# A change to a kernel

A Trainium2 kernel in Tile. Each change is traced through the code before it is run; then its result is given, and at the end why.

## The inputs

From the reference program:

~~~python
D_MODEL = 1024
BATCH = 1
SEQ = 256
DEPTH = 2
CTX_LEN = 256
GRID_W = 64
N_MOD = 9
D_FF = 2816
NORM_EPS = 1e-6
RWKV_HEAD = 64
D_RWKV = 3 * D_MODEL // 4
RWKV_HEADS = D_RWKV // RWKV_HEAD
DECAY_RANK = 64
ICLR_RANK = 64
GATE_RANK = 128
DECAY_SCALE = 0.606531
GN_EPS = 64e-5
D_FOURIER = D_MODEL // 4
FOURIER_GROUPS = 4
FOURIER_GROUP = D_FOURIER // FOURIER_GROUPS
D_A_IN = 3 * D_RWKV + DECAY_RANK + ICLR_RANK + GATE_RANK
D_EVEN_IN = D_A_IN + D_FOURIER
D_MIX_EVEN = D_RWKV + D_FOURIER
D_CONV = 3 * D_MODEL // 4
CONV_WIDTH = 31
POOL_WIDTHS = (2, 4, 8, 16)
D_POOL = D_MODEL // 4
POOL_GROUP = D_POOL // len(POOL_WIDTHS)
D_ODD_IN = 2 * D_CONV + D_POOL
D_MIX_ODD = D_CONV + D_POOL
HEAD_DIM = 64
ATTN_GROUPS = ((128, 1), (512, 4), (2048, 16))
N_GROUPS = len(ATTN_GROUPS)
HEADS_PER_GROUP = 6
N_ATTN_HEADS = N_GROUPS * HEADS_PER_GROUP
ATTN_WIDTH = N_ATTN_HEADS * HEAD_DIM
ATTN_OUT_WIDTH = HEADS_PER_GROUP * HEAD_DIM
NUM_BUCKETS = 32
MAX_DISTANCE = 2048
def setup_inputs(seed=0):
    out = dict(first_inputs(seed))
    for name, value in second_inputs(seed + 1).items():
        if name != "x":
            out[name + "_2"] = value
    return out
def setup_inputs(seed=0):
    import zlib
    import numpy as np
    out = dict(_drawn_inputs(seed))
    spreads = {}
    factors = {'ctx': 3.959,
     'c_ctx': 5.756,
     'e_k_k': 7.526,
     'e_gn_w': 7.342,
     'e_gn_b': 28.0,
     'o_conv_b': 8.0,
     'o_cnorm_g': 6.131,
     'o_pool_scale': 4.365,
     'rel_bias_2': 8.0,
     'b_in_2': 8.0}
    for name, (base, spread) in spreads.items():
        noise = np.random.default_rng([zlib.crc32(name.encode()), seed]).standard_normal(out[name].shape)
        drawn = base * np.exp(spread * noise) if base else spread * noise
        out[name] = __import__('jax').numpy.asarray(drawn.astype(out[name].dtype))
    for name, factor in factors.items():
        out[name] = (out[name] * factor).astype(out[name].dtype)
    return out
~~~

## The kernel

This version passes the check below. Parts that the changes do not touch are left out, as marked.

~~~python
from collections import deque
from contextlib import ExitStack
from itertools import chain
import numpy as np
import concourse.bass as bass
import concourse.tile as tile
from concourse import mybir
F32 = mybir.dt.float32
F16 = mybir.dt.float16
AF = mybir.ActivationFunctionType
OP = mybir.AluOpType
AX = mybir.AxisListType
PSUM = bass.MemoryType.PSUM
P = 128
D = 1024
KD = D // P
S = 256
DFF = 2816
KF = DFF // P
SW = 64.0
ISW = 1.0 / SW
DECAY = 0.606531
CH = 64
ALPHA = 4 ** 0.25
def _buckets(dist):
    me = 16
    large = me + (np.log(np.maximum(dist, me) / me) / np.log(2048 / me) * 16).astype(np.int32)
    return np.where(dist < me, dist, np.minimum(large, 31)).astype(np.int32)
def shape_constants():
    f = np.float32
    out = {}
    ident = np.eye(P)
    blk = np.kron(np.eye(2), np.ones((64, 64)))
    t = np.arange(CH)
    mask = np.zeros((2, CH, 2 * CH))
# ... lines 36 to 38 left out
    mask = np.concatenate([np.tile(mask[d], (2, 1)) for d in range(2)], axis=1)
# ... lines 40 to 72 left out
class Unit:
    def __init__(self, kind, src, k0, nk, cols, tag=None):
        self.kind, self.src, self.k0, self.nk, self.cols, self.tag = kind, src, k0, nk, cols, tag
        self.w = sum(w for _, w in cols)
        self.stage = self.t16 = None
    def hi(self, k, c, w=P):
        return self.t16[:, 0, k * self.w + c : k * self.w + c + w]
    def lo(self, k, c, w=P):
        return self.t16[:, 1, k * self.w + c : k * self.w + c + w]
class Weights:
    def __init__(self, nc, pool, plan, ns, nw, size=2048, ada=None):
        self.nc, self.pool, self.plan, self.ns, self.nw, self.size, self.ada = nc, pool, plan, ns, nw, size, ada
        self.loaded = self.ready = self.taken = 0
        self.open16 = 0
        self.released = [False] * len(plan)
        self.free = 0
    def _load(self):
        u = self.plan[self.loaded]
        u.stage = self.pool.tile([P, self.size], F32, tag="stage", name=f"stage{self.loaded}", bufs=self.ns)
        view = u.stage[:, : u.nk * u.w].rearrange("p (k w) -> p k w", k=u.nk)
        o = 0
        for c0, w in u.cols:
            src = u.src[u.k0 * P : (u.k0 + u.nk) * P, c0 : c0 + w].rearrange("(k p) w -> p k w", p=P)
            self.nc.sync.dma_start(view[:, :, o : o + w], src)
            o += w
        self.loaded += 1
    def _release(self, i):
        self.released[i] = True
        while self.free < len(self.plan) and self.released[self.free]:
            self.free += 1
    def _split(self, i):
        u = self.plan[i]
        n = u.nk * u.w
        u.t16 = self.pool.tile([P, 2, self.size], F16, tag="w16", name=f"w16_{i}", bufs=self.nw)
        self.nc.scalar.activation(u.t16[:, 0, :n], u.stage[:, :n], AF.Copy, scale=SW)
        self.nc.vector.scalar_tensor_tensor(
            u.t16[:, 1, :n], u.stage[:, :n], SW, u.t16[:, 0, :n], op0=OP.mult, op1=OP.subtract
        )
        self.open16 += 1
        self._release(i)
    def loads(self):
        while self.loaded < len(self.plan) and self.loaded - self.free < self.ns:
            self._load()
    def pump(self):
# ... lines 117 to 128 left out
    def take(self, tag=None):
        while self.plan[self.taken].kind in "ar":
            self.ada(self)
        return self.take_any(tag)
    def take_any(self, tag=None):
        if self.ready <= self.taken:
            self.pump()
        u = self.plan[self.taken]
        assert tag is None or u.tag == tag, (u.tag, tag)
        assert self.ready > self.taken
        self.taken += 1
        return u
    def done(self, *us):
        for u in us:
            if u.kind == "r":
                self._release(self.plan.index(u))
            else:
                self.open16 -= 1
        self.pump()
def units_k(src, nk, c0, w, tag, step=8):
    return [Unit("w", src, k, min(step, nk - k), [(c0, w)], tag) for k in range(0, nk, step)]
def ffn_units(gu, down, tag, gate=None, up=None):
    out = []
    for j in range(KF // 2):
        if gate is None:
            out.append(Unit("w", gu, 0, KD, [(256 * j, 256)], tag + "g"))
            out.append(Unit("w", gu, 0, KD, [(DFF + 256 * j, 256)], tag + "u"))
        else:
            out.append(Unit("w", gate, 0, KD, [(256 * j, 256)], tag + "g"))
            out.append(Unit("w", up, 0, KD, [(256 * j, 256)], tag + "u"))
    for j in range(4):
        out += units_k(down, KF, 256 * j, 256, tag + "d")
    return out
class list_steps:
    def __init__(self, gen, weight=None):
        self.gen, self.left, self.at = iter(gen), True, 0
    def step(self):
        self.at += 1
        if next(self.gen, StopIteration) is StopIteration:
            self.left = False
class Program:
    def __init__(self, tc, ins, out, stop=None):
        self.tc, self.nc, self.ins, self.out, self.stop = tc, tc.nc, ins, out, stop
        self.n = 0
    def mm(self, out, lhsT, rhs, start=False, stop=True):
        self.nc.tensor.matmul(out, lhsT, rhs, start=start, stop=stop, skip_group_check=True)
    def tr(self, out, in_, k=P):
        self.nc.tensor.matmul(out, in_, self.ident[:k, :k], start=True, stop=True, is_transpose=True, skip_group_check=True)
    def name(self, s):
        self.n += 1
        return f"{s}_{self.n}"
    def bank(self, tag="g", shape=(P, 512)):
        return self.psum.tile(list(shape), F32, tag=tag, name=self.name(tag), bufs=self.banks[tag])
    def tmp(self, shape, tag, dt=F32, bufs=2):
        return self.work.tile(list(shape), dt, tag=tag, name=self.name(tag), bufs=bufs)
    def mm3(self, out, wh, wl, xh, xl, start, stop):
        self.mm(out, wh, xh, start, False)
        self.mm(out, wh, xl, False, False)
        self.mm(out, wl, xh, False, stop)
    def load_vectors(self, items):
        nc, rows, place = self.nc, [], {}
        for key, ap, n in items:
# ... lines 191 to 193 left out
        self.vec = self.const.tile([P, total], F32, name="vec")
        at = 0
        flat = []
        for key, ap, n in items:
            flat.append((at, ap, n))
            at += n
        for b in range(0, total, P):
            e = min(b + P, total)
            st = self.load.tile([P, P], F32, tag="vrow", name=self.name("vrow"), bufs=2)
# ... lines 203 to 209 left out
        self.place = place
    def v(self, key, i=0, n=None):
        a, m = self.place[key]
        n = m - i if n is None else n
        return self.vec[:, a + i : a + i + n]
    def summed(self, bank, start=True, direct=0, T=S, n=KD, ones=None):
        ones = self.ones if ones is None else ones
        state = {"i": 0, "x": None, "start": start}
        def add(x):
            i = state["i"]
            state["i"] += 1
            if i < n - direct:
                if state["x"] is not None:
                    acc = self.tmp([P, T], "acc", bufs=2) if i == 1 else state["x"]
                    self.nc.gpsimd.tensor_tensor(acc, state["x"], x, op=OP.add)
                    x = acc
                state["x"] = x
                if i < n - direct - 1:
                    return
            self.mm(bank, ones, x, state["start"], i == n - 1)
            state["start"] = False
        return add
    def square(self, x, T, tag="sq", bufs=2):
        sq = self.tmp([P, T], tag, bufs=bufs)
        self.nc.scalar.activation(sq, x, AF.Square)
        return sq
    def warm_ln(self):
        d = self.tmp([P, 1], "dummy", bufs=2)
        self.nc.scalar.activation(d, self.eps6, AF.Ln, bias=self.eps6)
    def rstd(self, stat, T, eps, tag="rstd"):
        r = self.tmp([P, T], tag, bufs=2)
        self.nc.scalar.activation(r, stat, AF.Ln, bias=eps)
        self.nc.scalar.activation(r, r, AF.Exp, scale=-0.5)
        return r
    def split(self, hi, lo, x, hi_on="act"):
        if hi_on == "act":
            self.nc.scalar.activation(hi, x, AF.Copy)
        else:
            self.nc.vector.tensor_copy(hi, x)
        self.nc.vector.tensor_tensor(lo, x, hi, op=OP.subtract)
    def split_sum(self, hi, lo, x, b):
        self.nc.scalar.activation(hi, x, AF.Identity, bias=b)
        self.nc.vector.scalar_tensor_tensor(lo, x, b, hi, op0=OP.add, op1=OP.subtract)
    def ada_step(self, W):
        nc = self.nc
        u = W.take_any()
        l, a, kt = u.tag
# ... lines 257 to 259 left out
        ps = self.ada_bank
# ... lines 261 to 268 left out
        if kt == KD - 1:
            R = 32 * ng
# ... lines 271 to 285 left out
    def mod(self, l, k, which):
        return self.M[l][:, 8 * k : 8 * k + 8, which]
    def norm_scale(self, l, k, which, gkey, gi):
        t = self.small.tile([P, KD], F32, name=self.name("gs"))
        self.nc.vector.scalar_tensor_tensor(t, self.mod(l, k, which), 1.0, self.v(gkey, gi, KD), op0=OP.add, op1=OP.mult)
        return t
    def gate(self, l, k, which, f):
        t = self.small.tile([P, KD], F32, name=self.name("gate"))
        self.nc.vector.tensor_scalar(t, self.mod(l, k, which), f, None, op0=OP.mult)
        return t
    def modulated(self, kt, segs, rstd, y):
        nc = self.nc
        yh, yl = y
        for h, c0, gs, sh in segs:
            r = rstd[:, c0 : c0 + S]
            xn = self.tmp([P, S], "xn", bufs=3)
            nc.vector.scalar_tensor_tensor(xn, h[:, kt, :], gs[:, kt : kt + 1], r, op0=OP.mult, op1=OP.mult)
            self.split_sum(yh[:, kt, c0 : c0 + S], yl[:, kt, c0 : c0 + S], xn, sh[:, kt : kt + 1])
    def gate_up(self, W, T, y, hid, prep=None, tick=None):
# ... lines 305 to 307 left out
        two = T == S
        for j in range(KF // 2):
# ... lines 310 to 317 left out
            def ev(b, first):
                if two:
                    sg = self.hidden_pool.tile([P, 512], F32, tag="silu", name=self.name("silu"), bufs=2)
                    nc.scalar.activation(sg, bg, AF.Silu, scale=ISW)
                    h = self.hidden_pool.tile([P, 512], F32, tag="hid", name=self.name("hid"), bufs=2)
# ... lines 323 to 325 left out
                else:
                    sg = self.hidden_pool.tile([P, 512], F32, tag="silu", name=self.name("silu"), bufs=2)
                    nc.scalar.activation(sg, bs[2 * b], AF.Silu, scale=ISW)
                    h = self.hidden_pool.tile([P, 512], F32, tag="hid", name=self.name("hid"), bufs=2)
# ... lines 330 to 342 left out
            else:
# ... lines 344 to 351 left out
                if two:
                    ev(0, True)
            W.done(ug, uu)
    def project(self, W, T, x, nk, nblk, evac, tick=None, prep=None):
        xh, xl = x
        two = T == S
        for j in range(nblk):
            b = [self.bank()] if two else [self.bank(), self.bank()]
            k0 = 0
            while k0 < nk:
                u = W.take()
                for kt in range(u.nk):
                    if prep is not None and j == 0:
                        prep(k0 + kt)
                    for m in range(2):
                        o = b[0][:, m * S : m * S + S] if two else b[m]
                        self.mm3(o, u.hi(kt, m * P), u.lo(kt, m * P), xh[:, k0 + kt, :], xl[:, k0 + kt, :],
                                 k0 + kt == 0 and (m == 0 or not two), k0 + kt == nk - 1)
                k0 += u.nk
                if k0 < nk:
                    W.done(u)
                if tick:
                    tick()
            for m in range(2):
                evac(2 * j + m, b[0][:, m * S : m * S + S] if two else b[m])
            W.done(u)
    def run(self):
        nc, tc, ins = self.nc, self.tc, self.ins
        with ExitStack() as es:
            self.const = es.enter_context(tc.tile_pool(name="const", bufs=1))
            self.small = es.enter_context(tc.tile_pool(name="small", bufs=1))
            self.M = [self.const.tile([P, 72, 2], F32, name=f"M{l}") for l in range(2)]
            self.Hl = self.const.tile([P, KD, S], F32, name="Hl")
            self.ones = self.const.tile([P, P], F32, name="ones")
            self.ident = self.const.tile([P, P], F32, name="ident")
            self.eps6 = self.const.tile([P, 1], F32, name="eps6")
            nc.vector.memset(self.ones, 1.0 / D)
            nc.vector.memset(self.eps6, 1e-6)
            nc.sync.dma_start(self.ident, ins["k_a"][:, 0:P])
            self.rst = self.const.tile([P, S], F32, name="rst")
            if self.stop == "quick":
                nc.sync.dma_start(self.Hl, ins["quick"].rearrange("(k p) t -> p k t", p=P))
                self.rest()
                return self.output()
            with ExitStack() as es2:
                ypool = es2.enter_context(tc.tile_pool(name="y0", bufs=1))
                self.y0 = (ypool.tile([P, KD, 512], F16, name="y0h"), ypool.tile([P, KD, 512], F16, name="y0l"))
                self.first()
                if self.stop == "first":
                    return self.output()
                self.even()
            if self.stop != "even":
                self.rest()
            self.output()
    def first(self):
        nc, tc, ins = self.nc, self.tc, self.ins
        with ExitStack() as es:
            self.psum = es.enter_context(tc.tile_pool(name="ps1", bufs=1, space=PSUM))
            self.banks = {"g": 4, "m": 4}
            self.work = es.enter_context(tc.tile_pool(name="w1", bufs=2))
            hc = es.enter_context(tc.tile_pool(name="hc", bufs=1))
            Hc = hc.tile([P, KD, S], F32, name="Hc")
            self.cpad = hc.tile([P, KD, 32], F16, name="cpad")
            ring = es.enter_context(tc.tile_pool(name="ring1", bufs=1))
# ... lines 416 to 431 left out
            W = Weights(nc, ring, plan, 4, 4, ada=self.ada_step)
            nb = {"n": 0}
            with tc.tile_pool(name="xin", bufs=1) as xin:
                self.load = xin
                xt = {}
                for which, src in (("x", ins["x"]), ("c", ins["ctx"])):
                    for t in range(2):
                        xt[which, t] = xin.tile([P, D], F32, name=f"x{which}{t}")
                        nc.sync.dma_start(xt[which, t], src[0, t * P : (t + 1) * P, :])
                ct = xin.tile([16, P], F32, name="ct")
# ... lines 442 to 456 left out
                cs = xin.tile([16, P], F32, name="cs")
# ... lines 458 to 461 left out
                self.craw = xin.tile([P, KD, 32], F32, name="craw")
                nc.vector.memset(self.craw, 0.0)
                cv = xin.tile([P, KD, 2], F32, name="cv")
# ... lines 465 to 493 left out
            hidp = es.enter_context(tc.tile_pool(name="hid1", bufs=1))
            self.hidden_pool = hidp
            hid = (hidp.tile([P, KF, 512], F16, name="hh0"), hidp.tile([P, KF, 512], F16, name="hl0"))
# ... lines 497 to 502 left out
            self.warm_ln()
            def evac(m, ps):
                for v, H in enumerate((self.Hl, Hc)):
                    nc.vector.scalar_tensor_tensor(H[:, m, :], ps[:, v * S : v * S + S], gt[v][:, m : m + 1], H[:, m, :],
                                                   op0=OP.mult, op1=OP.add)
                sq = self.tmp([P, 512], "sq", bufs=2)
                nc.scalar.activation(sq[:, :S], self.Hl[:, m, :], AF.Square)
                nc.scalar.activation(sq[:, S:], Hc[:, m, :], AF.Square)
                add(sq)
# ... lines 512 to 520 left out
    def even(self):
        nc, tc, ins = self.nc, self.tc, self.ins
        with ExitStack() as es:
            ev = es.enter_context(tc.tile_pool(name="ev", bufs=1))
            self.work = es.enter_context(tc.tile_pool(name="w2", bufs=2))
            self.psum = es.enter_context(tc.tile_pool(name="ps2", bufs=1, space=PSUM))
            self.banks = {"g": 2, "m": 2, "n": 2, "w": 2}
            t = lambda shape, name, dt=F32: ev.tile(list(shape), dt, name=name)
            E = self.E = {}
# ... lines 530 to 550 left out
            for z in E["zpad"]:
                nc.gpsimd.memset(z, 0.0)
            E["N"], E["T"] = t([P, 16, 48], "N"), t([P, 1024], "T")
            second = t([P, 1], "second")
            nc.vector.tensor_reduce(second, self.ident.rearrange("p (a b c) -> p a b c", a=4, b=2)[:, :, 1, :], axis=AX.XY, op=OP.add)
            E["second"] = second
            E["S"] = t([P, 6, 2, P], "Sbd")
            nc.gpsimd.memset(E["S"], 0.0)
            E["zi"] = 0
            w = ins["e_w_in"][0]
            halves = lambda src, cols, tag: [Unit("w", src, k, 4, cols, tag) for k in (0, 4)]
            plan = halves(w, [(2304, 256)], "wag") + halves(w, [(2560, 256)], "u")
            for f in range(6):
# ... lines 564 to 569 left out
            ring = es.enter_context(tc.tile_pool(name="ring2", bufs=1))
            W = self.W = Weights(nc, ring, plan, 2, 2, size=1024)
# ... lines 572 to 580 left out
            self.warm_ln()
            def evac(m, ps):
                nc.vector.scalar_tensor_tensor(self.Hl[:, m, :], ps, gt[:, m : m + 1], self.Hl[:, m, :], op0=OP.mult, op1=OP.add)
                add(self.square(self.Hl[:, m, :], S, "R", 2))
# ... lines 585 to 587 left out
            def part(u, k, c, j, m):
                kt = u.k0 + k
                self.mm3(banks[j][:, m * S : m * S + S], u.hi(k, c), u.lo(k, c), oh[:, kt, :], ol[:, kt, :], kt == 0 and m == 0, kt == 5)
# ... lines 591 to 607 left out
            nc.scalar.activation(self.rst, self.rst, AF.Exp, scale=-0.5)
    def zshift(self, ps, ns, blk, out):
        nc, E = self.nc, self.E
        z = E["zpad"][E["zi"] % 2]
        E["zi"] += 1
        p3 = ps.rearrange("p (s t) -> p s t", t=S)
        nc.scalar.activation(z[:, :ns, 1 : S + 1], p3, AF.Copy, scale=E["hm"][:, blk : blk + 1])
        o3 = out.rearrange("p (s t) -> p s t", t=S)
        nc.gpsimd.tensor_tensor(o3, z[:, :ns, 0:S], z[:, :ns, 2 : S + 2], op=OP.add)
        nc.vector.scalar_tensor_tensor(o3, p3, E["om"][:, blk : blk + 1], o3, op0=OP.mult, op1=OP.add)
    def block(self, us, c, T, ps, first=True):
        yh, yl = self.y0
        for kt in range(KD):
            u, k = us[kt // 4], kt % 4
            self.mm3(ps[:, :T], u.hi(k, c), u.lo(k, c), yh[:, kt, :T], yl[:, kt, :T], first and kt == 0, kt == KD - 1)
    def even_gates(self, W):
        nc, E = self.nc, self.E
# ... lines 625 to 635 left out
    def ev_tile(self, shape, name, dt=F32):
        return self.work.tile(list(shape), dt, tag=name, name=name, bufs=1)
    def wkv_prepare(self, f, W):
        nc, E = self.nc, self.E
# ... lines 640 to 670 left out
        vb = self.bank()
# ... lines 672 to 677 left out
        nc.scalar.activation(sq, k, AF.Square, scale=kkc)
        nb = self.bank("m")
        self.mm(nb, E["blk"], sq, True, True)
        nc.vector.tensor_scalar(sq, nb, 1e-24, None, op0=OP.max)
        nc.scalar.activation(sq, sq, AF.Ln, scale=float(2.0**20))
        nc.scalar.activation(sq, sq, AF.Exp, scale=-0.5, bias=E["b10"])
        kk = self.tmp([P, 512], "kk", bufs=1)
        nc.vector.scalar_tensor_tensor(kk, k, kkc, sq, op0=OP.mult, op1=OP.mult)
        KR = self.tmp([P, 2, 768], "KR", bufs=3)
        KBT = self.tmp([P, 2, 2, 4, 2, CH], "KBT", bufs=1)
        PC = self.tmp([P, 8, 2], "PC")
        kds = []
        k3, kk3 = k.rearrange("p (s t) -> p s t", t=S), kk.rearrange("p (s t) -> p s t", t=S)
        for d in range(2):
            rv = (lambda x: x) if d == 0 else (lambda x: x[:, :, ::-1])
            s, a = sig[d], aa[d]
            for q in range(2):
# ... lines 695 to 736 left out
    def wkv_inverse(self, f):
        nc, E = self.nc, self.E
        KR = E["KR", f]
        KBT, v = E.pop(("keys", f))
        vr = self.tmp([P, 512], "kk", bufs=1)
        nc.gpsimd.tensor_copy(vr.rearrange("p (s t) -> p s t", t=S)[:, :, ::-1], v.rearrange("p (s t) -> p s t", t=S))
        SC, SR = self.tmp([P, 32, CH], "SC"), self.tmp([P, 16, CH], "SR")
        N, T = E["N"], E["T"]
        E["chunks", f] = SC, SR
        for q in (1, 0):
            for d in range(2):
                for x in range(2):
                    b = self.bank("m")
                    rows = slice(64 * x, 64 * x + 64)
                    kr = KR[rows, d, :].rearrange("p (a m) -> p a m", a=3)
                    for c in range(4):
                        if q == 0:
                            rhs = kr[:, 0:3:2, c * CH : c * CH + CH]
                        else:
                            rhs = KR[rows, d, S + c * CH : S + c * CH + 2 * CH]
                        self.mm(b[:, c * P : c * P + P], KBT[rows, d, q, c].rearrange("p a s -> p (a s)"), rhs, c == 0, c == 3)
                    u0 = ((q * 2 + d) * 2 + x) * 4
                    b3 = b.rearrange("p (c m) -> p c m", c=4)
                    for w in range(2 - q):
                        dst = SR[:, u0 : u0 + 4, :] if w else SC[:, u0 : u0 + 4, :]
                        m = E["mask"][:, d, w * CH : w * CH + CH].unsqueeze(1).to_broadcast([P, 4, CH])
                        nc.vector.tensor_tensor(dst, b3[:, :, w * CH : w * CH + CH], m, op=OP.mult)
        self.wkv_tokens(f, KBT, v, vr)
        half = lambda h: slice(64 + 32 * h, 96 + 32 * h)
        quarter = lambda h, g: slice(64 * h + 32 * g, 64 * h + 32 * g + 32)
        square = lambda h, g: SC[half(h), :, 32 * h + 16 * g : 32 * h + 16 * g + 16].rearrange("p u t -> p t u")
        for h in range(2):
            for g in range(2):
# ... lines 770 to 815 left out
    def wkv_tokens(self, f, KBT, v, vr):
        nc = self.nc
        KB = self.tmp([P, 2048], "KB").rearrange("p (d q c m) -> p d q c m", d=2, q=2, c=4)
        VU = self.tmp([P, 2, 2, 4, P], "VU")
        self.E["tokens", f] = KB, VU
        for d in range(2):
            for q in (1, 0):
                b = self.bank("m")
                for c in range(4):
                    self.tr(b[:, c * P : c * P + P], KBT[:, d, q, c].rearrange("p a s -> p (a s)"))
                nc.scalar.copy(KB[:, d, q].rearrange("p c m -> p (c m)"), b)
        for d in range(2):
            src = vr if d else v
            b = self.bank("m")
            for q in range(2):
                for h in range(2):
                    self.tr(b[:, (2 * q + h) * P : (2 * q + h + 1) * P], src[:, q * S + h * P : q * S + h * P + P])
            for h in range(2):
                nc.scalar.copy(VU[0:64, d].rearrange("p q (e h) m -> p (q e) h m", h=2)[:, :, h, :],
                               b[64 * h : 64 * h + 64, :].rearrange("p (e m) -> p e m", e=4))
    def wkv_apply(self, f):
        nc, E = self.nc, self.E
        (SC, SR), (KB, VU), St = E.pop(("chunks", f)), E.pop(("tokens", f)), E["S"]
        KR, PC, bon = E["KR", f], E["PC", f], E["bon", f]
        lo = slice(64, 128)
        at = (0, 1, 0, 2, 3, 4, 5)
        uix = lambda q, d, x, c: ((q * 2 + d) * 2 + x) * 4 + c
        for n in range(8):
            q, c = (1, n) if n < 4 else (0, n - 4)
            b = self.bank("w")
            for d in range(2):
                if n:
                    self.mm(b[lo, d * P : d * P + P], KR[:, d, q * S + c * CH : q * S + c * CH + CH], St[:, at[n - 1], d, :], d == 0, False)
                for x in range(2):
                    self.mm(b[lo, d * P + x * CH : d * P + x * CH + CH], SC[0:64, uix(q, d, x, c), 0:64],
                            VU[0:64, d, q, c, x * CH : x * CH + CH], n == 0 and d == 0 and x == 0, True)
            if 0 < n < 7:
                old = self.tmp([P, 2, CH], "st")
                for x in range(2):
                    rows = slice(64 * x, 64 * x + 64)
                    nc.gpsimd.tensor_tensor(old[rows], St[rows, at[n - 1], :, x * CH : x * CH + CH],
                                            PC[rows, n, :].unsqueeze(2).to_broadcast([64, 2, CH]), op=OP.mult)
            R = self.tmp([P, 256], "R")
            nc.scalar.copy(R[lo], b[lo, 0:256])
            for d in range(2):
                for x in range(2):
                    o = d * P + x * CH
                    self.mm(b[lo, 256 + o : 256 + o + CH], SC[lo, uix(q, d, x, c), :], R[lo, o : o + CH], d == 0 and x == 0, True)
            nc.scalar.copy(VU[lo, :, q, c, :], b[lo, 256:512].rearrange("p (d m) -> p d m", d=2))
            if n == 7:
                break
            for x in range(2):
                for d in range(2):
                    self.mm(b[64 * x : 64 * x + 64, d * CH : d * CH + CH], KB[:, d, q, c, x * CH : x * CH + CH],
                            VU[:, d, q, c, x * CH : x * CH + CH], d == 0, True)
            for d in range(2):
                for x in range(2):
                    rows = slice(64 * x, 64 * x + 64)
                    new, ps, pc = St[rows, at[n], d, x * CH : x * CH + CH], b[rows, d * CH : d * CH + CH], PC[rows, n, d : d + 1]
                    if n == 0:
                        nc.vector.tensor_scalar(new, ps, pc, None, op0=OP.mult)
                    else:
                        nc.vector.scalar_tensor_tensor(new, ps, pc, old[rows, d, :], op0=OP.mult, op1=OP.add)
        yb = self.bank("w")
        for cn in range(4):
            tt, hh = cn // 2, cn % 2
            rows = slice(64 * hh, 64 * hh + 64)
            o = tt * P
            for d in range(2):
# ... lines 885 to 893 left out
        yc = self.tmp([P, 4, 64], "yc", bufs=1)
        nc.vector.tensor_tensor(yc, y4, mu.unsqueeze(2).to_broadcast([P, 4, 64]), op=OP.subtract)
        sq = self.tmp([P, 4, 64], "of", bufs=1)
        nc.scalar.activation(sq, yc, AF.Square)
        var = self.tmp([P, 4], "var")
        nc.vector.tensor_reduce(var, sq, axis=AX.X, op=OP.add)
        nc.scalar.activation(var, var, AF.Ln, scale=1.0 / 64, bias=E["gne"])
        nc.scalar.activation(var, var, AF.Exp, scale=-0.5)
        nc.vector.tensor_tensor(yc, yc, var.unsqueeze(2).to_broadcast([P, 4, 64]), op=OP.mult)
        tb = self.bank("w")
        for t in range(2):
            self.tr(tb[:, t * P : t * P + P], yc[:, 2 * t : 2 * t + 2, :].rearrange("p h i -> p (h i)"))
        self.mm(tb[:, S:], E["gup", f], E["sg"], False, True)
        of = self.tmp([P, S], "of", bufs=1)
        nc.vector.scalar_tensor_tensor(of, tb[:, :S], self.v("e_gn_w", f, 1), bon, op0=OP.mult, op1=OP.add)
# ... lines 909 to 911 left out
        nc, E = self.nc, self.E
# ... lines 913 to 919 left out
        nc.scalar.activation(uT, ub, AF.Copy, scale=ISW)
# ... lines 921 to 935 left out
    def accumulate(self, stat, gt):
        nc = self.nc
        add = self.summed(stat[:, :S], direct=1)
        def evac(m, ps):
            nc.vector.scalar_tensor_tensor(self.Hl[:, m, :], ps, gt[:, m : m + 1], self.Hl[:, m, :], op0=OP.mult, op1=OP.add)
            add(self.square(self.Hl[:, m, :], S))
        return evac
    def half_ffn(self, W, l, k, gi, rst, y):
        with self.tc.tile_pool(name=self.name("hid"), bufs=1) as hp:
            self.hidden_pool = hp
            hid = (hp.tile([P, KF, S], F16, name=self.name("hh")), hp.tile([P, KF, S], F16, name=self.name("hl")))
            gs = self.norm_scale(l, k + 1, 0, "norm_g", 8 * gi)
            gt = self.gate(l, k + 2, 0, 0.5 * ISW)
            segs = [(self.Hl, 0, gs, self.mod(l, k, 0))]
            self.gate_up(W, S, y, hid, prep=lambda kt: self.modulated(kt, segs, rst, y))
            stat = self.bank("m")
            self.warm_ln()
            self.project(W, S, hid, KF, 4, self.accumulate(stat, gt))
            return self.rstd(stat[:, :S], S, self.eps6)
    def middle(self, W, y):
# ... lines 956 to 958 left out
        with self.tc.tile_pool(name="odd", bufs=1) as op:
# ... lines 960 to 967 left out
    CONV = ((0, "gpsimd"), (0, "vector"), (0, "vector"), (16, "gpsimd"), (16, "vector"), (31, None))
    ORDER = (0, 1, 2, 3, 5, 4)
    def taps(self, op):
        nc, ins = self.nc, self.ins
        cr = op.tile([31, 768], F32, name="convr")
        nc.scalar.dma_start(cr, ins["o_conv_w"][0])
        cw = op.tile([P, 6, 31], F32, name="convw")
# ... lines 975 to 978 left out
        id16 = op.tile([P, P], F16, name="ident16")
        nc.gpsimd.tensor_copy(id16, self.ident)
        diag = {}
        for f, (n, _) in enumerate(self.CONV):
            if n == 0:
                continue
            w, wh = op.tile([P, 3, 31], F32, name=f"cws{f}"), op.tile([P, 31], F16, name=f"cwh{f}")
# ... lines 986 to 989 left out
            diag[f] = op.tile([P, 2, n, P], F16, name=f"diag{f}")
# ... lines 991 to 994 left out
    def odd(self, W, y, rst, op, taps):
        nc, tc, ins = self.nc, self.tc, self.ins
        yh, yl = y
        cw, diag = taps
        t = lambda shape, name, dt=F32: op.tile(list(shape), dt, name=name)
# ... lines 1000 to 1011 left out
        stat = self.bank("m")
        for f in range(6):
# ... lines 1014 to 1021 left out
            sg = op.tile([P, S], F32, tag="sg", name=self.name("sg"), bufs=2)
# ... lines 1023 to 1029 left out
        nc.scalar.activation(q, bk, AF.Copy, scale=ISW)
# ... lines 1031 to 1040 left out
        for a in range(2):
# ... lines 1042 to 1045 left out
            pf = op.tile([P, S], F32, tag="sg", name=self.name("sg"), bufs=2)
            nc.scalar.activation(pf, b2[:, :S], AF.Copy, scale=self.v("o_pool_scale", a, 1))
            self.split(mix[0][:, 6 + a, :], mix[1][:, 6 + a, :], pf)
        for f in sorted(range(6), key=lambda f: -self.CONV[f][0]):
# ... lines 1050 to 1063 left out
            else:
                nc.scalar.activation(acc[:, f, :], up[:, f, n : n + S], AF.Identity, scale=cw[:, f, n : n + 1], bias=self.v("o_conv_b", f, 1))
                for k in range(n + 1, 31):
                    tap = op.tile([P, S], F32, tag="tap", name=self.name("tap"), bufs=3)
# ... lines 1068 to 1071 left out
        add = self.summed(stat[:, :S], direct=6, n=6, ones=ones)
        for f in self.ORDER:
            add(self.square(acc[:, f, :], S))
        r = self.rstd(stat[:, :S], S, self.eps6)
        def prep(kt):
            if kt >= 6:
                return
            xn = self.tmp([P, S], "xn", bufs=3)
            nc.vector.tensor_tensor(xn, acc[:, kt, :], r, op=OP.mult)
            nc.scalar.activation(xn, xn, AF.Silu, scale=self.v("o_cnorm_g", kt, 1))
            self.split(mix[0][:, kt, :], mix[1][:, kt, :], xn)
        stat2 = self.bank("m")
        gt = self.gate(1, 5, 0, ISW)
        self.project(W, S, mix, KD, 4, self.accumulate(stat2, gt), prep=prep)
        return self.rstd(stat2[:, :S], S, self.eps6)
    def tokmajor(self, u, c0, w, bank, y):
        yh, yl = y
        for tt in range(2):
            o = bank[:, tt * w : tt * w + w]
            for kt in range(KD):
                tk = slice(tt * P, tt * P + P)
                self.mm(o, yh[:, kt, tk], u.hi(kt, c0, w), tt == 0 and kt == 0, False)
                self.mm(o, yh[:, kt, tk], u.lo(kt, c0, w), False, False)
                self.mm(o, yl[:, kt, tk], u.hi(kt, c0, w), False, kt == KD - 1)
    def final_norm(self, rst, y):
        nc = self.nc
        for kt in range(KD):
            h = self.Hl[:, kt, :]
            nc.vector.scalar_tensor_tensor(h, h, self.v("final_g", kt, 1), rst, op0=OP.mult, op1=OP.mult)
            self.split(y[0][:, kt, :], y[1][:, kt, :], h)
    def residual(self, stat):
        nc = self.nc
        sums, squares = self.summed(stat[:, S:], direct=1), self.summed(stat[:, :S], False, direct=1)
        def evac(m, ps):
            x = self.Hl[:, m, :]
            nc.vector.scalar_tensor_tensor(x, x, SW * ALPHA, ps, op0=OP.mult, op1=OP.add)
            sums(x)
            squares(self.square(x, S))
        return evac
    def layer_norm(self, stat, gkey, bkey, l):
        nc = self.nc
        mean = stat[:, S:]
        var = self.tmp([P, S], "var", bufs=1)
        nc.scalar.activation(var, mean, AF.Square)
        nc.vector.scalar_tensor_tensor(var, var, -1.0, stat[:, :S], op0=OP.mult, op1=OP.add)
        nc.vector.tensor_scalar(var, var, 0.0, None, op0=OP.max)
        r = self.rstd(var, S, self.epsln)
        def prep(kt, y):
            x = self.Hl[:, kt, :]
            g, b = self.v(gkey, 8 * l + kt, 1), self.v(bkey, 8 * l + kt, 1)
            xn = self.tmp([P, S], "xn", bufs=3)
            nc.vector.tensor_tensor(xn, x, mean, op=OP.subtract)
            nc.vector.scalar_tensor_tensor(xn, xn, g, r, op0=OP.mult, op1=OP.mult)
            if y is not None:
                self.split_sum(y[0][:, kt, :], y[1][:, kt, :], xn, b)
            (nc.vector if y is None else nc.gpsimd).tensor_scalar(x, xn, b, None, op0=OP.add)
        return prep
    def bias_tables(self, pool):
        nc, ins = self.nc, self.ins
        with self.tc.tile_pool(name="bt", bufs=1) as bt:
            oh = bt.tile([32, 3, 384], F32, name="onehot")
            ma = bt.tile([6, 3, 384], F32, name="maskadd")
            rb = bt.tile([32, 18], F32, name="relb")
# ... lines 1135 to 1137 left out
            vec = bt.tile([6, 3, 384], F32, name="bvec")
# ... lines 1139 to 1142 left out
            d = nc.dram_tensor("bias_by_distance", (6, 3, 384), F32, kind="Internal").ap()
            nc.scalar.dma_start(d, vec)
            B = pool.tile([P, 6, 3, S], F32, name="biasT")
# ... lines 1146 to 1150 left out
    def second(self, W, y, rst):
        nc, tc, ins = self.nc, self.tc, self.ins
        with ExitStack() as es:
            c2 = es.enter_context(tc.tile_pool(name="c2", bufs=1))
            self.epsln = c2.tile([P, 1], F32, name="epsln")
            nc.vector.memset(self.epsln, 1e-5 * SW * SW)
            self.epsgn = c2.tile([P, 1], F32, name="epsgn")
# ... lines 1158 to 1160 left out
            for l in range(2):
                with tc.tile_pool(name=f"mix{l}", bufs=1) as mp:
# ... lines 1163 to 1168 left out
                with tc.tile_pool(name=f"ff{l}", bufs=1) as hp:
                    self.hidden_pool = hp
                    hid = (hp.tile([P, KF, S], F16, name=f"hh2{l}"), hp.tile([P, KF, S], F16, name=f"hl2{l}"))
# ... lines 1172 to 1180 left out
    def hybrid(self, W, l, y, mp):
        nc, tc, ins = self.nc, self.tc, self.ins
        t = lambda shape, name, dt=F32: mp.tile(list(shape), dt, name=f"{name}{l}")
        tmp = lambda shape, tag, dt=F32, bufs=2: mp.tile(list(shape), dt, tag=tag, name=self.name(tag), bufs=bufs)
# ... lines 1185 to 1191 left out
        nc.vector.tensor_scalar(bq, self.v("b_in_2", 91 * l, 9), 0.125, None, op0=OP.mult)
        bias = lambda blk: self.v("b_in_2", 91 * l + blk, 1)
# ... lines 1194 to 1197 left out
        def tick(n=1):
            for _ in range(n):
                if side:
                    if next(side[0], StopIteration) is StopIteration:
                        side.popleft()
        def blocks(u, bank):
            for m in range(2):
                for kt in range(KD):
                    self.mm3(bank[:, m * S : m * S + S], u.hi(kt, m * P), u.lo(kt, m * P), yh[:, kt, :], yl[:, kt, :],
                             kt == 0 and m == 0, kt == KD - 1)
                    if kt == 3:
                        tick()
                tick()
        def vbias(runs):
            w = sum(n for _, n in runs)
            vb = tmp([P, 512], "vb", bufs=1)[:, :w]
            o = 0
            for c, n in runs:
                nc.gpsimd.dma_start(vb[:, o : o + n], ins["b_in_2"][l : l + 1, c : c + n].to_broadcast([P, n]))
                o += n
            return vb
        back = lambda x: x.rearrange("p (a t) -> p a t", a=2)[:, :, ::-1]
        def attn_in(p):
            q, k, v = tmp([P, 3, S], "aq"), tmp([P, 3, S], "ak"), tmp([P, 2, 384], "av")
# ... lines 1222 to 1392 left out
        stat = self.bank("m")
# ... lines 1394 to 1396 left out
    def rest(self):
        nc, tc, ins = self.nc, self.tc, self.ins
        with ExitStack() as es:
            self.psum = es.enter_context(tc.tile_pool(name="ps3", bufs=1, space=PSUM))
            self.banks = {"g": 3, "m": 2, "s": 1, "o": 1}
            self.work = es.enter_context(tc.tile_pool(name="w3", bufs=2))
            yp = es.enter_context(tc.tile_pool(name="y3", bufs=1))
            y = (yp.tile([P, KD, S], F16, name="yh"), yp.tile([P, KD, S], F16, name="yl"))
# ... lines 1405 to 1413 left out
                def au(p):
                    r = [Unit("w", w, 0, KD, [(384 * g + P * p, P), (1152 + 384 * g + P * p, P)], "qk") for g in range(3)]
                    r.append(Unit("w", w, 0, KD, [(2304 + P * p, P), (2304 + 384 + P * p, P)], "av"))
                    r.append(Unit("w", w, 0, KD, [(2304 + 768 + P * p, P)], "av"))
                    return r
                def ru(h):
                    r = [Unit("w", w, 0, KD, [(3456 + 256 * h, 256)], "r"), Unit("w", w, 0, KD, [(4480 + 256 * h, 256)], "r")]
                    r += [Unit("w", w, 0, KD, [(5504 + 512 * h + 256 * i, 256)], "rv") for i in range(2)]
                    r += [Unit("w", w, 0, KD, [(7552 + 512 * h + 256 * i, 256)], "rg") for i in range(2)]
                    return r
# ... lines 1424 to 1430 left out
            ring = es.enter_context(tc.tile_pool(name="ring3", bufs=1))
            W = Weights(nc, ring, plan, 3, 4)
# ... lines 1433 to 1437 left out
    def output(self):
        nc = self.nc
        with self.tc.tile_pool(name="outp", bufs=1) as pool, self.tc.tile_pool(name="ops", bufs=2, space=PSUM) as ps:
            for t in range(2):
                st = pool.tile([P, D], F32, name=f"out{t}")
                for q in range(2):
                    b = ps.tile([P, 512], F32, tag="d", name=self.name("d"))
                    for k in range(4):
                        self.tr(b[:, k * P : (k + 1) * P], self.Hl[:, 4 * q + k, t * P : (t + 1) * P])
                    nc.vector.tensor_copy(st[:, q * 512 : (q + 1) * 512], b)
                nc.sync.dma_start(self.out[0, t * P : (t + 1) * P, :], st)
_SHAPE = (1, S, D)
def build(inputs, stop=None):
# ... lines 1451 to 1455 left out
    for name, a in every.items():
        a = np.ascontiguousarray(a)
        arrays[f"in_{name}"] = a
        aps[name] = nc.dram_tensor(f"in_{name}", a.shape, mybir.dt.from_np(a.dtype), kind="ExternalInput").ap()
    out = nc.dram_tensor("out_0", _SHAPE, F32, kind="ExternalOutput").ap()
# ... lines 1461 to 1464 left out
def kernel(**inputs):
    from concourse.bass_utils import run_bass_kernel_spmd
    nc, arrays = build({k: np.asarray(v) for k, v in inputs.items()})
    r = run_bass_kernel_spmd(nc, [arrays], core_ids=[0])
    return r.results[0]["out_0"]
~~~

## The check

Each version is built for the chip and then run in the instruction-level simulator with its race detector on. The run must end, and the outputs must be finite and agree with the reference within bounds. A version can fail by a data race, a semaphore race, a deadlock, NaN or inf, wrong values, a read of memory that it has not written, or a refusal by the build. The simulator fills memory that was never written with NaN and refuses most reads of bytes that still belong to an earlier tile. Tile gives a tile its slot at its first write; tiles of one tag take their slots in the order in which the code first writes them, while other ready work may be reordered; a deadlock over slots is found when the kernel is built.

## Change 1, to the kernel above

~~~diff
--- before.py
+++ after.py
@@ -356,24 +356,27 @@
         xh, xl = x
         two = T == S
         for j in range(nblk):
-            b = [self.bank()] if two else [self.bank(), self.bank()]
+            apart = not two or j == nblk - 1
+            b = [self.bank(), self.bank()] if apart else [self.bank()]
             k0 = 0
             while k0 < nk:
                 u = W.take()
-                for kt in range(u.nk):
-                    if prep is not None and j == 0:
+                order = [(kt, m) for kt in range(u.nk) for m in range(2)]
+                if two and apart and k0 + u.nk == nk:
+                    order.sort(key=lambda x: x[1])
+                for kt, m in order:
+                    if prep is not None and j == 0 and m == 0:
                         prep(k0 + kt)
-                    for m in range(2):
-                        o = b[0][:, m * S : m * S + S] if two else b[m]
-                        self.mm3(o, u.hi(kt, m * P), u.lo(kt, m * P), xh[:, k0 + kt, :], xl[:, k0 + kt, :],
-                                 k0 + kt == 0 and (m == 0 or not two), k0 + kt == nk - 1)
+                    o = b[m][:, :T] if apart else b[0][:, m * S : m * S + S]
+                    self.mm3(o, u.hi(kt, m * P), u.lo(kt, m * P), xh[:, k0 + kt, :], xl[:, k0 + kt, :],
+                             k0 + kt == 0 and (m == 0 or apart), k0 + kt == nk - 1)
                 k0 += u.nk
                 if k0 < nk:
                     W.done(u)
                 if tick:
                     tick()
             for m in range(2):
-                evac(2 * j + m, b[0][:, m * S : m * S + S] if two else b[m])
+                evac(2 * j + m, b[m][:, :T] if apart else b[0][:, m * S : m * S + S])
             W.done(u)
     def run(self):
         nc, tc, ins = self.nc, self.tc, self.ins
@@ -554,6 +557,8 @@
             second = t([P, 1], "second")
             nc.vector.tensor_reduce(second, self.ident.rearrange("p (a b c) -> p a b c", a=4, b=2)[:, :, 1, :], axis=AX.XY, op=OP.add)
             E["second"] = second
+            E["KR"] = t([P, 2, 3, 4, 2, CH], "KRbd")
+            nc.gpsimd.memset(E["KR"], 0.0)
             E["S"] = t([P, 6, 2, P], "Sbd")
             nc.gpsimd.memset(E["S"], 0.0)
             E["zi"] = 0
@@ -683,7 +688,7 @@
         nc.scalar.activation(sq, sq, AF.Exp, scale=-0.5, bias=E["b10"])
         kk = self.tmp([P, 512], "kk", bufs=1)
         nc.vector.scalar_tensor_tensor(kk, k, kkc, sq, op0=OP.mult, op1=OP.mult)
-        KR = self.tmp([P, 2, 768], "KR", bufs=3)
+        KR = self.tmp([P, 2, 768], "KR")
         KBT = self.tmp([P, 2, 2, 4, 2, CH], "KBT", bufs=1)
         PC = self.tmp([P, 8, 2], "PC")
         kds = []
@@ -743,24 +748,26 @@
         SC, SR = self.tmp([P, 32, CH], "SC"), self.tmp([P, 16, CH], "SR")
         N, T = E["N"], E["T"]
         E["chunks", f] = SC, SR
+        BD = E["KR"]
+        for d in range(2):
+            for x in range(2):
+                h = slice(64 * x, 64 * x + 64)
+                nc.scalar.copy(BD[h, d, :, :, x, :], KR[h, d].rearrange("p (a c t) -> p a c t", a=3, t=CH))
+        u5 = lambda X, q, d: X[:, 16 * q + 8 * d : 16 * q + 8 * d + 8, :].rearrange("p (x c) t -> p c x t", x=2)
         for q in (1, 0):
             for d in range(2):
-                for x in range(2):
+                n = 4 if q else 2
+                for c0 in range(0, 4, n):
                     b = self.bank("m")
-                    rows = slice(64 * x, 64 * x + 64)
-                    kr = KR[rows, d, :].rearrange("p (a m) -> p a m", a=3)
-                    for c in range(4):
-                        if q == 0:
-                            rhs = kr[:, 0:3:2, c * CH : c * CH + CH]
-                        else:
-                            rhs = KR[rows, d, S + c * CH : S + c * CH + 2 * CH]
-                        self.mm(b[:, c * P : c * P + P], KBT[rows, d, q, c].rearrange("p a s -> p (a s)"), rhs, c == 0, c == 3)
-                    u0 = ((q * 2 + d) * 2 + x) * 4
-                    b3 = b.rearrange("p (c m) -> p c m", c=4)
+                    for c in range(c0, c0 + n):
+                        rhs = BD[:, d, 1, c] if q else BD[:, d, 0:3:2, c]
+                        rhs = rhs.rearrange("p x t -> p (x t)") if q else rhs.rearrange("p a x t -> p a (x t)")
+                        w = 512 // n
+                        self.mm(b[:, (c - c0) * w : (c - c0) * w + w], KBT[:, d, q, c].rearrange("p a s -> p (a s)"), rhs, c == c0, c == c0 + n - 1)
+                    b5 = b.rearrange("p (c w x t) -> p c w x t", c=n, x=2, t=CH)
                     for w in range(2 - q):
-                        dst = SR[:, u0 : u0 + 4, :] if w else SC[:, u0 : u0 + 4, :]
-                        m = E["mask"][:, d, w * CH : w * CH + CH].unsqueeze(1).to_broadcast([P, 4, CH])
-                        nc.vector.tensor_tensor(dst, b3[:, :, w * CH : w * CH + CH], m, op=OP.mult)
+                        m = E["mask"][:, d, w * CH : w * CH + CH].unsqueeze(1).unsqueeze(1).to_broadcast([P, n, 2, CH])
+                        nc.vector.tensor_tensor(u5(SR if w else SC, q, d)[:, c0 : c0 + n], b5[:, :, w], m, op=OP.mult)
         self.wkv_tokens(f, KBT, v, vr)
         half = lambda h: slice(64 + 32 * h, 96 + 32 * h)
         quarter = lambda h, g: slice(64 * h + 32 * g, 64 * h + 32 * g + 32)
@@ -844,17 +851,19 @@
             q, c = (1, n) if n < 4 else (0, n - 4)
             b = self.bank("w")
             for d in range(2):
-                if n:
-                    self.mm(b[lo, d * P : d * P + P], KR[:, d, q * S + c * CH : q * S + c * CH + CH], St[:, at[n - 1], d, :], d == 0, False)
                 for x in range(2):
                     self.mm(b[lo, d * P + x * CH : d * P + x * CH + CH], SC[0:64, uix(q, d, x, c), 0:64],
-                            VU[0:64, d, q, c, x * CH : x * CH + CH], n == 0 and d == 0 and x == 0, True)
-            if 0 < n < 7:
-                old = self.tmp([P, 2, CH], "st")
+                            VU[0:64, d, q, c, x * CH : x * CH + CH], d == 0 and x == 0, n == 0)
+            for d in range(2):
+                if n:
+                    self.mm(b[lo, d * P : d * P + P], KR[:, d, q * S + c * CH : q * S + c * CH + CH], St[:, at[n - 1], d, :], False, True)
+            if n < 7:
+                sb = self.bank("w")
                 for x in range(2):
-                    rows = slice(64 * x, 64 * x + 64)
-                    nc.gpsimd.tensor_tensor(old[rows], St[rows, at[n - 1], :, x * CH : x * CH + CH],
-                                            PC[rows, n, :].unsqueeze(2).to_broadcast([64, 2, CH]), op=OP.mult)
+                    h = slice(64 * x, 64 * x + 64)
+                    for d in range(2):
+                        if n:
+                            self.mm(sb[h, d * CH : d * CH + CH], self.ident[:, h], St[:, at[n - 1], d, h], d == 0, False)
             R = self.tmp([P, 256], "R")
             nc.scalar.copy(R[lo], b[lo, 0:256])
             for d in range(2):
@@ -865,17 +874,13 @@
             if n == 7:
                 break
             for x in range(2):
+                h = slice(64 * x, 64 * x + 64)
                 for d in range(2):
-                    self.mm(b[64 * x : 64 * x + 64, d * CH : d * CH + CH], KB[:, d, q, c, x * CH : x * CH + CH],
-                            VU[:, d, q, c, x * CH : x * CH + CH], d == 0, True)
-            for d in range(2):
-                for x in range(2):
-                    rows = slice(64 * x, 64 * x + 64)
-                    new, ps, pc = St[rows, at[n], d, x * CH : x * CH + CH], b[rows, d * CH : d * CH + CH], PC[rows, n, d : d + 1]
-                    if n == 0:
-                        nc.vector.tensor_scalar(new, ps, pc, None, op0=OP.mult)
-                    else:
-                        nc.vector.scalar_tensor_tensor(new, ps, pc, old[rows, d, :], op0=OP.mult, op1=OP.add)
+                    self.mm(sb[h, d * CH : d * CH + CH], KB[:, d, q, c, h], VU[:, d, q, c, h], n == 0 and d == 0, True)
+            for x in range(2):
+                h = slice(64 * x, 64 * x + 64)
+                nc.vector.tensor_tensor(St[h, at[n], :, h], sb[h, : 2 * CH].rearrange("p (d i) -> p d i", d=2),
+                                        PC[h, n, :].unsqueeze(2).to_broadcast([64, 2, CH]), op=OP.mult)
         yb = self.bank("w")
         for cn in range(4):
             tt, hh = cn // 2, cn % 2
@@ -897,8 +902,8 @@
         nc.scalar.activation(sq, yc, AF.Square)
         var = self.tmp([P, 4], "var")
         nc.vector.tensor_reduce(var, sq, axis=AX.X, op=OP.add)
-        nc.scalar.activation(var, var, AF.Ln, scale=1.0 / 64, bias=E["gne"])
-        nc.scalar.activation(var, var, AF.Exp, scale=-0.5)
+        nc.scalar.activation(var, var, AF.Sqrt, scale=1.0 / 64, bias=E["gne"])
+        nc.vector.reciprocal(var, var)
         nc.vector.tensor_tensor(yc, yc, var.unsqueeze(2).to_broadcast([P, 4, 64]), op=OP.mult)
         tb = self.bank("w")
         for t in range(2):
@@ -935,7 +940,7 @@
             self.split(E["o"][0][:, 6 + m, :], E["o"][1][:, 6 + m, :], fo)
     def accumulate(self, stat, gt):
         nc = self.nc
-        add = self.summed(stat[:, :S], direct=1)
+        add = self.summed(stat[:, :S], direct=2)
         def evac(m, ps):
             nc.vector.scalar_tensor_tensor(self.Hl[:, m, :], ps, gt[:, m : m + 1], self.Hl[:, m, :], op0=OP.mult, op1=OP.add)
             add(self.square(self.Hl[:, m, :], S))
@@ -1101,7 +1106,7 @@
             self.split(y[0][:, kt, :], y[1][:, kt, :], h)
     def residual(self, stat):
         nc = self.nc
-        sums, squares = self.summed(stat[:, S:], direct=1), self.summed(stat[:, :S], False, direct=1)
+        sums, squares = self.summed(stat[:, S:], direct=1), self.summed(stat[:, :S], False, direct=2)
         def evac(m, ps):
             x = self.Hl[:, m, :]
             nc.vector.scalar_tensor_tensor(x, x, SW * ALPHA, ps, op0=OP.mult, op1=OP.add)
@@ -1213,7 +1218,7 @@
             vb = tmp([P, 512], "vb", bufs=1)[:, :w]
             o = 0
             for c, n in runs:
-                nc.gpsimd.dma_start(vb[:, o : o + n], ins["b_in_2"][l : l + 1, c : c + n].to_broadcast([P, n]))
+                nc.sync.dma_start(vb[:, o : o + n], ins["b_in_2"][l : l + 1, c : c + n].to_broadcast([P, n]))
                 o += n
             return vb
         back = lambda x: x.rearrange("p (a t) -> p a t", a=2)[:, :, ::-1]
~~~

### Trace

1. The hunks, in the diff's order.
   - `project`: the last `j` takes two "g" banks, the last unit is ordered by `m`, and `prep` runs at `m == 0`.
   - `even`: new `E["KR"]`, [P,2,3,4,2,64] F32, 12288 bytes a partition, zeroed.
   - `wkv_prepare`: tag "KR" drops from 3 slots to 2.
   - `wkv_inverse`: scalar copies into `BD`, full-height matmuls into "m" banks, and masks through `u5`.
   - `wkv_apply`: SC matmuls go before KR matmuls. The state is carried in a second "w" bank `sb` through `ident`, tag "st" goes, and one vector multiply per `x` writes `St`.
   - Group norm: Ln/Exp becomes Sqrt and `reciprocal`.
   - `accumulate`: `direct=2`.
   - `residual`: `direct=2` for squares only.
   - `vbias`: the DMA moves from the gpsimd to the sync queue.

2. `project`, T = 256, nk = 22, nblk = 4. For j = 0..2 there is one bank, and the order is (0,0),(0,1),(1,0)... as before. For j = 3 there are two banks, with units of 8, 8 and 6. The first unit starts at kt 0 with m = 0 and m = 1, each in its own bank, so neither start clears the other. The last unit does all m = 0, then all m = 1. With nk = 8 the only unit is sorted, and each `m` still starts at kt 0. `prep` runs at j = 0, which is not apart for nblk 4, so kt's `prep` precedes both its matmuls. Three "g" slots in `rest` hold j = 2's bank and both of j = 3's. With T = 512, `b[m][:, :T]` is the old whole bank. This closes.

3. `BD`: are all its bytes defined and zero where needed? `nc.gpsimd.memset(E["KR"], 0.0)` covers the tile. The copies write only `BD[h, d, :, :, x, :]` for rows of head x, so the cross-head blocks stay zero for every f. `KR[h, d]` is 768 = 3·4·64. The old reads already covered a = 0, a = 2 and columns 256..511, so no unwritten column is newly read. The key "KR" differs from the tuple ("KR", f).

4. Matmul shapes. For q = 1, n = 4, w = 128 and rhs is [P,128]. For q = 0, n = 2, w = 256 and rhs is [P,2,128], so 512 columns fill one bank. Contraction over 128 rows with zero cross blocks gives each head's old product. `b5` has w = 1 or 2. `u5` takes units 16q + 8d + 4x + c, equal to `uix`; for SR q = 0 gives at most unit 15 of 16. The start clears once per bank, and later columns overwrite. This closes.

5. KR with two slots: could f + 2 wait on f for ever? PC, written in `wkv_prepare` and read in `wkv_apply`, already has two slots and nearly the same life. The order of calls in `even` is left out, and so is most of the SBUF total (growth 12288 − 6144 − 1024 = 5120 bytes). Neither shows a failure.

6. `wkv_apply`, bank `b`. At n = 0 the first SC matmul starts and the other three overwrite. At n = 1 the first SC starts, all 256 columns get written, then KR adds with start False onto set bits. The sum is the same as before. The second half starts only after `R` is copied, as dependencies require.

7. Bank `sb`. n = 0: KB with d = 0 starts per x, on separate quadrant pairs; d = 1 overwrites. n = 3: `ident[:, h]` picks rows h of `St[:, 0, d, h]` (at[2] = 0), d = 0 starts, d = 1 overwrites, then KB adds without start. n = 6 writes at[6] = 5. (state + update)·PC equals the old expression. "w" first writes alternate b, sb, b, sb; b(n+1) needs b(n)'s VU copy, and sb(n+1) needs sb(n)'s St write. Both are earlier work, so no cycle forms. The vector multiply has one PSUM input, as the Trainium skill's PSUM page permits.

8. Group norm: 1/sqrt(var/64 + gne) is the same function. Sqrt is in ScalarE's tables and `reciprocal` is on VectorE. The page on ScalarE warns of a loose sqrt budget, but its measured error is tens of ULP. This closes.

9. `accumulate`, n = 8, direct = 2. i = 0..4 return; i = 5 issues the matmul with start True; i = 6 and 7 issue with start False. There is one group in its bank, and all eight tiles are counted.

10. `residual`: two groups share `stat`, one 2 KiB bank of 512 F32. `sums` uses `stat[:, S:]`, start True, direct 1; `squares` uses `stat[:, :S]`, start False, direct 2. The squares group relies on the sums group's start to clear the bank. Does sums still come first?
    - m = 0..4: both return.
    - m = 5: sums has i = 5 < 6, so it returns. squares has i = 5, not below n − direct − 1 = 5, so it issues `mm(stat[:, :S], ones, acc, False, False)`.
    - m = 6: sums reaches i = 6 and issues its first matmul with start True. squares then issues i = 6 with start False.
    - m = 7: both finish with start False.
    Before, both first matmuls came at m = 6, sums ahead of squares.

11. Effect at m = 6. The Trainium skill's PSUM page says a starting matmul clears the written bits of the whole bank on the quadrants it writes, not just its columns. So the sums start clears the bits of `stat[:, :S]`. The squares matmul of i = 6 then finds clear bits and overwrites the sum of tiles 0..5. Only tiles 6 and 7 remain in `stat[:, :S]`. The m = 5 matmul itself adds onto whatever the slot held if old bits are set, yet that result is discarded too. No NaN is carried on by this path.

12. Could the scheduler put the sums start ahead? In code, squares of m = 5 come first, and their gpsimd sum is queued before sums' m = 6 sum. Nothing printed delays them past it.

13. Consequence in `layer_norm`: `var` = (two tiles' squares)/D − mean². It is far too small, about a quarter of the right second moment, and clamped at 0 if negative. `rstd` is therefore about twice too large or more, but finite because of `epsln`. Calls of `residual` are in omitted lines, but `layer_norm` reads exactly this pair of halves. A later norm would renormalise scale, but its own variance is also wrong.

14. `vbias` on sync: the operand is an F32-to-F32 copy with a broadcast source, which HWDGE allows. Its wait on slot "vb" depends on consumers whose weights are requested earlier. No failure shows.

15. Ranking: the cleared squares group is met on the expected order and leaves finite wrong variances. The m = 5 accumulation onto an earlier tile's bytes could conceivably be refused as a stale read, a lesser possibility. The forecast is wrong values.

Verdict before the run: it gives wrong values (chance of passing: 3 in 100).

### Result

The version read memory that it had not written, or went out of bounds.

~~~text
RuntimeError: Attempt to read data for psum tensor m_1321_19369 (id: 578) accessed memory that's potentially conflicting with
  - m_1284_18342 (line 181, 
~~~

## Trying a fix

Step 10 found it, step 15 this refusal. `m_1321_19369` is likely `stat`: the unstarted squares matmul adds onto bytes of `m_1284_18342`, reported at line 181 before the message is cut. `sums` must start the bank first; `direct=2` there keeps the earlier squares.

~~~diff
--- before.py
+++ after.py
@@ -1107,5 +1107,5 @@
     def residual(self, stat):
         nc = self.nc
-        sums, squares = self.summed(stat[:, S:], direct=1), self.summed(stat[:, :S], False, direct=2)
+        sums, squares = self.summed(stat[:, S:], direct=2), self.summed(stat[:, :S], False, direct=2)
         def evac(m, ps):
             x = self.Hl[:, m, :]
~~~

At m = 5 both groups now issue, `sums(x)` first with start True, so the squares matmul finds clear bits and overwrites. Tiles 6 and 7 then add to both halves. No tile or byte is added. The remaining risk is a fault in the other hunks that this one hid. A pass is expected. Chance of passing: 89 in 100.

The patched version passed the check.

The pass confirms that giving `sums` the earlier start removes the refusal. The patch cures the fault and adds no order beyond the bank's own start. It keeps both `direct=2` hunks and gives up one gpsimd addition before the sums' first matmul. Another mend in the same line would give the start to `squares` and none to `sums`, since `squares` issues first at m = 5. The call that passes `m_1321_19369` to `residual` lies in left-out lines, but the patch alters only `residual`, and the refusal goes with it. The patched version was not run on a chip.

## Why change 1 failed

The rule that decides is in two parts. By the Trainium skill's PSUM page, a matmul without `first_mm` adds where the written bit is set, and by the check's stated rule most reads of bytes that still belong to an earlier tile are refused. Before the change both groups in `residual` had `direct=1`, so `sums(x)` started the bank at m = 6 just ahead of the first squares matmul.

A chip would be harmed (not run). By the same page `first_mm` clears the bits of the whole 2 KiB bank in the written quadrants, so the start at m = 6 makes the squares matmul of i = 6 overwrite the sum of tiles 0 to 5, with no error raised.

The trace in hindsight. Steps 10 and 11 reached the real lines and counted them correctly. The error is in what step 11 left out of account and step 15 ranked. Step 11 says the m = 5 matmul "adds onto whatever the slot held if old bits are set, yet that result is discarded too", and step 15 calls a refusal "a lesser possibility". It was assumed that a discarded sum costs nothing, but the accumulate is itself a read, and it comes one trip before the start at m = 6.

`"m": 2` in `rest`, with many `self.bank("m")` uses, makes an earlier tile in the slot the expected case. Ranking by what is met first gives the refused read. The wrong variance of step 13 is the later harm of the same fault; in the patched version the start comes first at m = 5, which removes both harms.

To carry over. When a change moves the first matmul of a group that has no start of its own, or the start that such a group relies on, check that the start it relies on in that bank is still issued earlier. If it is not, the first accumulate onto the old slot is already a refused read where the earlier tile left written bits, before any wrong sum is used.
